# A change to a kernel

A Trainium2 kernel in raw Bass. Each change is traced through the code before it is run; then its result is given, and at the end why.

## The inputs

From the reference program:

~~~python
D_MODEL = 1024
BATCH = 1
SEQ = 256
DEPTH = 1
D_MIX = D_MODEL
D_CONV = D_MIX // 2
CONV_GROUPS = 8
CONV_GROUP_DIM = D_CONV // CONV_GROUPS
CONV_WIDTH = 3
GDN_HEADS = 4
GDN_HEAD_DIM = (D_MIX - D_CONV) // GDN_HEADS
GDN_WIDTH = GDN_HEADS * GDN_HEAD_DIM
GDN_CONV_WIDTH = 4
GDN_CHUNK = 64
D_FF = 2816
NORM_EPS = 1e-6
D_IN_PROJ = 3 * D_CONV + 4 * GDN_WIDTH + 2 * GDN_HEADS
CONV_DIM = 1024
CONV_KERNEL = 31
N_HEADS = 8
QK_NOPE_DIM = 128
QK_ROPE_DIM = 64
V_HEAD_DIM = 128
Q_LORA_RANK = 384
KV_LORA_RANK = 256
ROPE_THETA = 10000.0
Q_BLOCK = 128
D_FF_2 = 4 * D_MODEL
N_BRANCHES = 2
EPS = 1e-6
IN_WIDTHS = (2 * CONV_DIM, Q_LORA_RANK, KV_LORA_RANK, QK_ROPE_DIM, N_BRANCHES * D_MODEL)
IN_DIM = sum(IN_WIDTHS)
IN_SPLIT = tuple(int(v) for v in np.cumsum(IN_WIDTHS)[:-1])
_drawn_inputs = setup_inputs
def setup_inputs(seed=0):
    out = dict(first_inputs(seed))
    for name, value in second_inputs(seed + 1).items():
        if name != "x":
            out[name + "_2"] = value
    return out
def setup_inputs(seed=0):
    import zlib
    import numpy as np
    out = dict(_drawn_inputs(seed))
    spreads = {}
    factors = {'gdn_A_log': 3.783,
     'gdn_dt_bias': 8.0,
     'gdn_out_norm': 3.848,
     'ffn2_norm': 3.378,
     'b_ada_2': 3.886,
     'g_pre_mix_2': 7.503,
     'g_post_mix_2': 8.0,
     'g_pre_mlp_2': 8.0,
     'g_post_mlp_2': 8.0,
     'conv_b_2': 52.902,
     'conv_norm_g_2': 7.974,
     'conv_norm_b_2': 64.0,
     'q_norm_g_2': 8.0,
     'kv_norm_g_2': 8.0}
    for name, (base, spread) in spreads.items():
        noise = np.random.default_rng([zlib.crc32(name.encode()), seed]).standard_normal(out[name].shape)
        drawn = base * np.exp(spread * noise) if base else spread * noise
        out[name] = __import__('jax').numpy.asarray(drawn.astype(out[name].dtype))
    for name, factor in factors.items():
        out[name] = (out[name] * factor).astype(out[name].dtype)
    return out
~~~

## The kernel

This version passes the check below. Parts that the changes do not touch are left out, as marked.

~~~python
from contextlib import ExitStack
import numpy as np
import concourse.bass as bass
from concourse import mybir
F32 = mybir.dt.float32
F32R = mybir.dt.float32r
BF16 = mybir.dt.bfloat16
I32 = mybir.dt.int32
ACT = mybir.ActivationFunctionType
ALU = mybir.AluOpType
AX_X = mybir.AxisListType.X
P = 128
T = 256
D = 1024
KT = D // P
EPS = 1e-6
D_FF = 2816
FF_STEPS = D_FF // 256
D_CONV = 512
HEADS = 4
DH = 128
CH = 128
UNITS = HEADS * (T // CH)
LEVELS = 7
# ... lines 25 to 27 left out
NH = 8
NOPE = 128
ROPE = 64
Q_LAT = 384
KV_LAT = 256
D_MLP = 4096
# ... lines 34 to 54 stand in the diff
                      (0, "ffn2_norm", 8), (0, "final_norm", 8), (0, "conv_short_w", 12), (0, "gdn_conv_w", 48),
                      (1, "g_pre_mix_2", 8), (1, "g_post_mix_2", 8), (1, "g_pre_mlp_2", 8), (1, "g_post_mlp_2", 8),
                      (1, "conv_b_2", 8), (1, "conv_norm_g_2", 8), (1, "conv_norm_b_2", 8), (1, "q_norm_g_2", 3),
                      (1, "kv_norm_g_2", 2), (1, "c_2", 8), (1, "b_ada_2", 48)):
    VECS[_name] = (_g, _rows[_g])
    _rows[_g] += _n
_rows[2] = _rows[3] = 124
STAGE_ROWS = tuple(_rows)
# ... lines 63 to 69 left out
    swap = np.zeros((P, P))
# ... lines 71 to 101 left out
    restart = np.ones((8, T))
# ... lines 103 to 114 left out
    def ffn(name):
        plan.extend([(name + "_gate", 0), (name + "_up", 0)])
        for k in range(1, FF_STEPS):
            plan.extend([(name + "_gate", k), (name + "_up", k), (name + "_down", k - 1)])
        plan.append((name + "_down", FF_STEPS - 1))
# ... lines 120 to 157 left out
PLAN = slab_plan()
# ... lines 159 to 165 left out
    phase, step = PLAN[s]
# ... lines 167 to 183 left out
    def sync(self):
        self.engine.wait_ge(self.semaphore, self.n)
def slab_floats(s):
    phase, step = PLAN[s]
# ... lines 188 to 192 left out
def two_blocks(nc, a):
    with ExitStack() as ctx:
        def sem(name):
            return ctx.enter_context(nc.semaphore(name))
        def sb(name, shape, dt=F32, where=ctx):
            return where.enter_context(nc.sbuf_tensor(name, shape, dt))
        con = sb("con", [P, N_CONST])
        raw = sb("raw", [P, SLOTS, SLAB])
        wh = sb("wh", [P, SLOTS, SLAB], F32R)
        wl = sb("wl", [P, SLOTS, SLAB], F32R)
        resid = sb("resid", [P, KT, T])
# ... lines 204 to 210 stand in the diff
        rstd = sb("rstd", [P, T])
        std = sb("std", [P, T])
        zero = sb("zero", [1, 512], BF16)
        fh = sb("fh", [P, 2, T], F32R)
        fl = sb("fl", [P, 2, T], F32R)
        hid = sb("hid", [P, 4, 2 * T])
        a_log = sb("a_log", [4, 2])
        ipos = sb("ipos", [P, T], I32)
        g_cum = sb("g_cum", [4, T])
        beta_row = sb("beta_row", [4, T])
        att_col = sb("att_col", [P, 16])
        with ExitStack() as first:
            work1 = sb("work1", [P, 17600], where=first)
# ... lines 224 to 230 stand in the diff
            return con[0:rows, C[name]:C[name] + width]
        ident, ones = const("ident", P), const("ones", P)
        eps = const("eps", 1)
        def col(name, t, rows=P):
# ... lines 235 to 241 left out
        def spread(ap, n):
            return ap.unsqueeze(1).to_broadcast([ap.shape[0], n, ap.shape[1]])
# ... lines 244 to 250 left out
        def tiles(ap, n):
            return ap.rearrange("p (n t) -> p n t", n=n)
# ... lines 253 to 255 left out
        t_mat, tt_mat, x_mat = (w_qkvp[:, n * 1024:(n + 1) * 1024] for n in range(3))
# ... lines 257 to 285 left out
        qn = tiles(w_qn, KT)
# ... lines 287 to 293 left out
        kr_raw = w2(T)
        kr = w2(T)
        cosines = w2(T)
        sines = w2(T)
        stage = tiles(lt_mat[:, 0:512], 4)
# ... lines 299 to 308 left out
        def S(name):
            name = SHARED.get(name, (name, 0))[0]
            if name not in named:
                named[name] = sem("s_" + name)
            return named[name]
        def at(name, count):
            return S(name), count + SHARED.get(name, (name, 0))[1]
        slot_loaded = [sem(f"slot{i}_loaded") for i in range(SLOTS)]
# ... lines 317 to 323 left out
        rows = {n: w.rearrange("(k p) n -> p k n", p=P) for n, w in dram.items()}
# ... lines 325 to 329 left out
        def _(sp):
# ... lines 331 to 333 left out
            def free(s):
                if not isinstance(s, int) or s >= SLOTS:
                    sp.wait_ge(low_done, s - SLOTS + 1)
            def wide(s, slot_of, w, c0):
                free(s)
                sp.dma_start(slot(slot_of, KT), rows[w][:, :, bass.ds(c0, 256)]).then_inc(slot_loaded[slot_of % SLOTS], 16)
# ... lines 340 to 349 stand in the diff
                    wide(s + 1, s + 1, w_in, D_FF + 256 * k)
                    deep(s + 2, s + 2, w_out, k - 1)
                with sp.Fori(0, FF_STEPS - start) as i:
                    s = s0 + 3 * start - 1
# ... lines 354 to 359 stand in the diff
            ffn("ffn1", "ffn1_w_in", "ffn1_w_out", 2)
            for n, c0 in enumerate(MIX_COL):
                s = FIRST["mix"] + n
                if n == MIX_AB:
                    free(s)
                    dst = raw[:, s % SLOTS, 0:KT * P].rearrange("p (k m) -> p k m", k=KT)
                    for m, c in ((0, 3584), (32, 3588)):
                        sp.dma_start(dst[:, :, m:m + HEADS], rows["w_mix_in"][:, :, c:c + HEADS])\
# ... lines 368 to 376 stand in the diff
                wide(s + 1, s + 1, "w_in_2", 1024 + 256 * n)
            s = FIRST["lat"]
            wide(s, s, "w_in_2", gq)
            wide(s + 1, s + 1, "w_in_2", gq + 256)
            free(s + 2)
            for m, c, n in ((0, gq + 512, 128), (128, gq + 640, ROPE), (192, gq + 640, ROPE)):
                sp.dma_start(slot(s + 2, KT)[:, :, m:m + n], rows["w_in_2"][:, :, c:c + n])\
                    .then_inc(slot_loaded[(s + 2) % SLOTS], 16)
            uq = rows["w_uq_2"].rearrange("p k (h c) -> p k h c", c=NOPE + ROPE)
            for n in range(3):
                s = FIRST["uq"] + n
                free(s)
                for k in range(3):
                    dst = slot(s, 3)[:, k, :]
                    if n < 2:
                        dst, src = dst.rearrange("p (h c) -> p h c", h=4), uq[:, k, 4 * n:4 * n + 4, 0:NOPE]
                    else:
                        dst, src = dst.rearrange("p (h c) -> p h c", h=NH), uq[:, k, :, NOPE:NOPE + ROPE]
                    sp.dma_start(dst, src).then_inc(slot_loaded[s % SLOTS], 16)
            ukv = rows["w_ukv_2"].rearrange("p k (h c) -> p k h c", c=2 * P)
            for n in range(2):
                s = FIRST["ukv"] + n
                free(s)
                for k in range(2):
                    dst = slot(s, 2)[:, k, :].rearrange("p (h c) -> p h c", h=NH)
                    sp.dma_start(dst, ukv[:, k, :, n * P:(n + 1) * P]).then_inc(slot_loaded[s % SLOTS], 16)
# ... lines 403 to 414 left out
            for tk in range(2):
                sp.wait_ge(*at("out_ready", 4 * (tk + 1)))
                sp.dma_start(out_rows[:, tk, :], upad_out[:, tk, :]).then_inc(S("stored"), 16)
            sp.wait_ge(*at("stored", 32))
        @block.gpsimd
        def _(pool):
            ps_ = Steps(pool, s_pstep)
# ... lines 422 to 439 stand in the diff
            pool.wait_ge(*at("glu", 4))
            for k in range(TAPS):
                for t in range(DVE_TILES, KT):
                    dst = conv[:, t, :] if k == 0 else tmp[:, t - DVE_TILES, :]
                    if k == 0:
                        ins = pool.tensor_scalar(dst, upad[:, t, k:k + T], tap(k, t), col("conv_b_2", t), ALU.mult, ALU.add)
                    else:
                        ins = pool.tensor_scalar(dst, upad[:, t, k:k + T], tap(k, t), 0.0, ALU.mult, ALU.add)
                ps_(ins)
                ps_.sync()
                if k:
                    ins = pool.tensor_tensor(conv[:, DVE_TILES:KT, :], conv[:, DVE_TILES:KT, :], tmp, ALU.add)
                    if k == TAPS - 1:
                        ins.then_inc(S("long_conv"), 1)
# ... lines 454 to 457 left out
        def _(act):
            st = Steps(act, s_astep)
            def cast(s):
                act.wait_ge(slot_loaded[s % SLOTS], landed(s))
                if s >= SLOTS:
                    act.wait_ge(taken, s - SLOTS + 1)
                n = slab_floats(s)
                act.activation(wh[:, s % SLOTS, 0:n], raw[:, s % SLOTS, 0:n], ACT.Copy).then_inc(high_done, 1)
            def cast_in_loop(s, i, per, count):
# ... lines 467 to 477 stand in the diff
                act.activation(dst, src, ACT.Sqrt, scale=1.0 / width, bias=eps[0:dst.shape[0], :]).then_inc(S(n + "_std"), 1)
            def ffn(name):
                s0 = FIRST[name + "_gate"]
                def silu(count):
                    act.wait_ge(*at(name + "_gate", count))
                    act.activation(hid[:, 1, :], hid[:, 0, :], ACT.Silu).then_inc(S(name + "_silu"), 1)
                def round_hidden(count):
                    act.wait_ge(*at(name + "_h", count))
# ... lines 486 to 491 stand in the diff
                    s = s0 + 2
                    cast_in_loop(s + 3, i, 3, 1)
                    silu(i + 2)
                    cast_in_loop(s + 4, i, 3, 1)
                    act.wait_ge(taken, i * 3 + (s + 3))
# ... lines 497 to 503 stand in the diff
                if name == "conv_short_w" or name == "gdn_conv_w":
                    src = src[0].rearrange("k (t p) -> (k t) p", p=P)
                elif name == "final_norm":
                    src = src.rearrange("(t p) -> t p", p=P)
                elif name == "gdn_out_norm":
# ... lines 509 to 533 stand in the diff
            for n in range(6):
                cast(s0 + n + 3)
                act.wait_ge(*at("conv4_done", 2 * (n + 1)))
                act.activation(qkv[:, 2 * n:2 * n + 2, :], qkv[:, 2 * n:2 * n + 2, :], ACT.Silu).then_inc(S("qkv_silu"), 1)
                if n < 4:
                    act.wait_ge(*at("qkv_silu", n + 1))
                    if n == 0:
                        act.wait_ge(*at("n2_stat", 1))
                    act.activation(sq[:, 2 * n:2 * n + 2, :], qkv[:, 2 * n:2 * n + 2, :], ACT.Square).then_inc(S("qk_sq"), 1)
            cast(s0 + 6 + 3)
            act.wait_ge(*at("small_loaded", 48))
            act.wait_ge(*at("ab_abs", 1))
            st(act.activation(a_log[:, 0:1], a_log[:, 0:1], ACT.Exp))
            act.activation(small[0:4, 2, :], small[0:4, 1, :], ACT.Exp).then_inc(S("ab_exp"), 1)
            act.wait_ge(*at("ab_one", 1))
            act.activation(small[0:4, 4, :], small[0:4, 3, :], ACT.Ln).then_inc(S("ab_ln"), 1)
            act.activation(beta_row[0:4, :], small[0:4, 5, :], ACT.Sigmoid).then_inc(S("beta"), 1)
            cast(s0 + 7 + 3)
# ... lines 552 to 567 left out
            act.activation(tiles(b_mat, 4)[:, :, 0:CH], g_row[:, :, CH:2 * CH], ACT.Exp).then_inc(S("g_exp"), 1)
# ... lines 569 to 596 left out
            for c in range(2):
                act.wait_ge(*at("o_mm", c + 1))
                act.activation(o_t[:, :, c * CH:(c + 1) * CH], tiles(ps[3 + 2 * c][:, :], 4), ACT.Copy).then_inc(S("o_t"), 1)
# ... lines 600 to 761 left out
        def _(dve):
# ... lines 763 to 772 left out
            def norm_in(n, gain):
                for t in range(KT):
                    dve.wait_ge(*at(n + "_xh", t + 1))
                    dve.scalar_tensor_tensor(xl[:, t, :], resid[:, t, :], col(gain, t), xh[:, t, :].bitcast(F32),
                                             ALU.mult, ALU.subtract).then_inc(S(n + "_xl"), 1)
            def inverse(n, dst, src):
                dve.wait_ge(*at(n + "_std", 1))
                dve.reciprocal(dst, src).then_inc(S(n + "_rstd"), 1)
# ... lines 781 to 783 left out
            def ffn(name, n):
                s0 = FIRST[name + "_gate"]
                def gate(s, count):
                    dve.wait_ge(taken, s + 1)
                    scaled(pair(hid[:, 0, :]), ps[4]).then_inc(S(name + "_gate"), 1)
                def up(s, count):
                    dve.wait_ge(taken, s + 1)
                    scaled(pair(hid[:, 2, :]), ps[5]).then_inc(S(name + "_up"), 1)
                def hidden(count):
                    dve.wait_ge(*at(name + "_silu", count))
                    dve.wait_ge(*at(name + "_up", count))
                    dve.tensor_tensor(hid[:, 3, :], hid[:, 1, :], hid[:, 2, :], ALU.mult).then_inc(S(name + "_h"), 1)
                def rest(count):
                    dve.wait_ge(*at(name + "_fh", count))
                    dve.tensor_tensor(fl[:, :, :], pair(hid[:, 3, :]), fh[:, :, :].bitcast(F32), ALU.subtract)\
                        .then_inc(S(name + "_fl"), 1)
                inverse(n, rstd[:, :], std[:, :])
                gate(s0, 1)
                sub(s0 + 3)
                up(s0 + 1, 1)
                sub(s0 + 4)
                hidden(1)
                rest(1)
                with dve.Fori(0, FF_STEPS - 1) as i:
                    s = s0 + 2
                    gate(i * 3 + s, i + 2)
                    sub_in_loop(s + 3, i, 3)
                    up(i * 3 + (s + 1), i + 2)
                    sub_in_loop(s + 4, i, 3)
                    hidden(i + 2)
                    rest(i + 2)
                    sub_in_loop(s + 5, i, 3)
                s = s0 + 3 * FF_STEPS - 1
                dve.wait_ge(taken, s + 1)
                for b in range(4):
                    dve.scalar_tensor_tensor(resid[:, 2 * b:2 * b + 2, :], pair(ps[b][:, :]), 0.5,
                                             resid[:, 2 * b:2 * b + 2, :], ALU.mult, ALU.add).then_inc(S(name + "_resid"), 1)
                sub(s + 3)
            dve.wait_ge(*at("x_turned", 4))
# ... lines 823 to 836 stand in the diff
            inverse("n2", rstd[:, :], std[:, :])
            s0 = FIRST["mix"]
            dve.wait_ge(*at("pads", 2))
            def evac(n, dst):
                dve.wait_ge(taken, s0 + n + 1)
                scaled(dst, ps[4 + n % 2]).then_inc(S("mix_evac"), 1)
                dve.wait_ge(*at("mix_evac", n + 1))
            for n in range(6):
                evac(n, qkvp[:, 2 * n:2 * n + 2, 3:3 + T])
                sub(s0 + n + 3)
                for k in range(4):
                    for t in (2 * n, 2 * n + 1):
                        if k == 0:
                            ins = dve.tensor_scalar(qkv[:, t, :], qkvp[:, t, 0:T], col("gdn_conv_w", t), None, ALU.mult)
                        else:
                            ins = dve.scalar_tensor_tensor(qkv[:, t, :], qkvp[:, t, k:k + T], col("gdn_conv_w", 12 * k + t),
                                                           qkv[:, t, :], ALU.mult, ALU.add)
                        if k == 3:
                            ins.then_inc(S("conv4_done"), 1)
                    if k < 3:
                        st(ins)
                        st.sync()
            dve.wait_ge(taken, s0 + MIX_AB + 1)
            dve.tensor_tensor(small[0:4, 5, :], ps[4][0:4, 0:T], rstd[0:4, :], ALU.mult)
            st(dve.tensor_tensor(small[0:4, 0, :], ps[4][32:36, 0:T], rstd[32:36, :], ALU.mult))
            st.sync()
            dve.wait_ge(*at("small_loaded", 48))
            dve.tensor_scalar(small[0:4, 0, :], small[0:4, 0, :], a_log[:, 1:2], None, ALU.add).then_inc(S("mix_evac"), 1)
            dve.wait_ge(*at("mix_evac", MIX_AB + 1))
            dve.scalar_tensor_tensor(small[0:4, 1, :], small[0:4, 0, :], -1.0, small[0:4, 0, :], ALU.mult, ALU.min).then_inc(S("ab_abs"), 1)
            sub(s0 + MIX_AB + 3)
            dve.wait_ge(*at("ab_exp", 1))
            dve.tensor_scalar(small[0:4, 3, :], small[0:4, 2, :], 1.0, None, ALU.add).then_inc(S("ab_one"), 1)
# ... lines 870 to 888 left out
            dve.tensor_tensor_scan(g_cum[0:4, :], const("restart", T, 4), small[0:4, 4, :], 0.0, ALU.mult, ALU.add)\
# ... lines 890 to 896 left out
            dve.tensor_scalar(small[0:8, 7, :], small[0:8, 7, :], const("qk_scale", 1, 8), None, ALU.mult).then_inc(S("qk_row"), 1)
# ... lines 898 to 936 left out
            for b in range(2):
# ... lines 938 to 940 left out
                ins.then_inc(S("short_out"), 1)
# ... lines 942 to 952 left out
            st(dve.tensor_tensor(tiles(dt_mat, UNITS), tiles(dt_mat, UNITS), spread(const("upper", P), UNITS), ALU.mult))
            st.sync()
            for b in range(2):
                dve.wait_ge(*at("at_mm", b + 1))
                ins = dve.tensor_tensor(at_mat[:, b * 512:(b + 1) * 512], ps[b][:, :], dt_mat[:, b * 512:(b + 1) * 512], ALU.mult)
            ins.then_inc(S("at_done"), 1)
# ... lines 959 to 963 left out
            for b in range(2):
                dve.wait_ge(*at("mo_xh", b + 1))
                dve.tensor_tensor(xl[:, 2 * b:2 * b + 2, :], cb[:, 2 * b:2 * b + 2, :], xh[:, 2 * b:2 * b + 2, :].bitcast(F32),
                                  ALU.subtract).then_inc(S("mo_xl"), 1)
            dve.wait_ge(*at("inv_start", 2))
            with dve.Fori(0, LEVELS) as i:
                dve.tensor_tensor(tiles(b_mat, UNITS), tiles(lt_mat, UNITS),
                                  con[:, bass.ds(i * P + C["levels"], P)].unsqueeze(1).to_broadcast([P, UNITS, P]), ALU.mult)\
# ... lines 972 to 983 left out
            dve.wait_ge(*at("v_mm", 1))
# ... lines 985 to 1002 stand in the diff
                dve.wait_ge(*at("o_spread", b + 1))
# ... lines 1004 to 1012 left out
            for n in range(4):
                s = FIRST["mix_out"] + n
                dve.wait_ge(taken, s + 1)
                dve.tensor_tensor(resid[:, 2 * n:2 * n + 2, :], pair(ps[4 + n % 2][:, :]), resid[:, 2 * n:2 * n + 2, :],
                                  ALU.add).then_inc(S("mix_resid"), 1)
                sub(s + 3)
            dve.wait_ge(*at("mix_resid", 4))
            norm_in("n3", "ffn2_norm")
            ffn("ffn2", "n3")
            dve.wait_ge(*at("ffn2_resid", 4))
# ... lines 1023 to 1028 stand in the diff
            st.sync()
            dve.tensor_tensor(kr_raw, kr_raw, rstd[:, :], ALU.mult).then_inc(S("m2"), 1)
            dve.wait_ge(*at("x2_scaled", KT))
            st(dve.tensor_tensor(resid[:, :, :], resid[:, :, :], spread(rstd[:, :], KT), ALU.mult))
            st.sync()
            inverse("g", rstd[:, :], kr)
            for t in range(KT):
                st(dve.scalar_tensor_tensor(kn[:, t, :], resid[:, t, :], mods[:, 0, t:t + 1], rstd[:, :], ALU.mult, ALU.mult))
                st.sync()
                dve.tensor_scalar(kn[:, t, :], kn[:, t, :], ada[:, t:t + 1], None, ALU.add).then_inc(S("h_f"), 1)
# ... lines 1039 to 1041 left out
            for n in range(4):
                s = FIRST["glu"] + 2 * n
                sub(s + 3)
                dve.wait_ge(*at("glu_sig", n + 1))
                dve.tensor_tensor(upad[:, 2 * n:2 * n + 2, PAD:PAD + T], pair(ps[4][:, :]), pair(hid[:, 0, :]), ALU.mult)\
                    .then_inc(S("glu"), 1)
                sub(s + 4)
            dve.wait_ge(*at("glu", 4))
            dve.wait_ge(*at("small_loaded", 48))
            c1, c2, c3 = two_pi()
            magic = 12582912.0
            lim = 3.1415925
            ang, turns = hid[:, 1, 0:T], hid[:, 1, T:2 * T]
            st(dve.tensor_copy(ang, ipos[:, :]))
            st.sync()
            st(dve.tensor_scalar(ang, ang, const("inv_freq", 1), None, ALU.mult))
            st.sync()
            for dst, quarter, shift in ((sines, 0.0, 0.0), (cosines, 0.25, float(np.float32(np.pi / 2)))):
                st(dve.tensor_scalar(turns, ang, float(np.float32(1 / (2 * np.pi))), quarter, ALU.mult, ALU.add))
# ... lines 1061 to 1065 left out
                src = ang
# ... lines 1067 to 1073 left out
                if quarter:
                    ins.then_inc(S("angles"), 1)
# ... lines 1076 to 1099 left out
            dve.tensor_tensor(lat[:, 3:5, :], lat[:, 3:5, :], spread(hid[:, 1, T:2 * T], 2), ALU.mult).then_inc(S("lat_n"), 1)
# ... lines 1101 to 1251 left out
        def _(pe):
# ... lines 1253 to 1279 left out
            def column_sums(n, src, k_tiles, out, ready, signal=True):
                pe.wait_ge(*at(*ready))
                for k in range(k_tiles):
                    mm = pe.matmul(out, ones, src(k), start=(k == 0), stop=(k == k_tiles - 1), skip_group_check=True)
                if signal:
# ... lines 1285 to 1290 stand in the diff
                column_sums(n, lambda k: sq[:, k, :], KT, ps[6][:, 0:T], (n + "_sq", 1))
# ... lines 1292 to 1297 stand in the diff
                    pe.wait_ge(*at(name + "_gate", i + 1))
                    wide(i * 3 + s, ps[4], xh, xl, slab=s)
                    pe.wait_ge(*at(name + "_up", i + 1))
# ... lines 1301 to 1315 stand in the diff
                for t in (2 * b, 2 * b + 1):
                    for tk in range(2):
# ... lines 1318 to 1325 stand in the diff
                if n >= 2:
                    pe.wait_ge(*at("mix_evac", n - 1))
                wide(s0 + n, ps[4 + n % 2], xh, xl, m_tiles=1 if n == MIX_AB else 2, **kw)
            mix(0, tile_ready="n2_xl", tile_base=one)
            column_sums("n2", lambda k: sq[:, k, :], KT, ps[6][:, 0:T], ("n2_sq", 1))
            for n in range(1, 9):
                mix(n)
            def row_sums(n, name, count, ready):
                pe.wait_ge(*at(*ready))
                sel = const(name, 8 * count).rearrange("p (t r) -> p t r", r=8)
                for t in range(count):
                    mm = pe.matmul(ps[0][0:8, 0:T], sel[:, t, :], sq[:, t, :], start=(t == 0), stop=(t == count - 1),
                                   skip_group_check=True)
                mm.then_inc(S(n + "_stat"), 1)
            def spread_rows(n, name, src, count, k_rows, banks=0):
                sel = const(name, P * count, k_rows).rearrange("p (t m) -> p t m", m=P)
                for t in range(count):
                    mm = pe.matmul(ps[banks + t // 2][:, (t % 2) * T:(t % 2 + 1) * T], sel[:, t, :], src,
                                   start=(t % 2 == 0), stop=True, skip_group_check=True)
                    if t % 2:
                        mm.then_inc(S(n), 1)
            pe.wait_ge(*at("ffn1_resid", 4))
            row_sums("qk", "row_of", 8, ("qk_sq", 4))
            mix(9)
            pe.wait_ge(*at("qk_row", 1))
            spread_rows("qk_spread", "row_sel", small[0:8, 7, :], 8, 8)
# ... lines 1352 to 1391 left out
            for u in range(UNITS):
# ... lines 1393 to 1408 stand in the diff
            pe.wait_ge(*at("inv_start", 2))
# ... lines 1410 to 1423 stand in the diff
            mm.then_inc(S("v_mm"), 1)
            for h in range(HEADS):
                mm = pe.matmul(unit(ps[1], h), unit(k_be, h), unit(tt_mat, HEADS + h), start=(h == 0), stop=True,
                               skip_group_check=True)
# ... lines 1428 to 1443 left out
            for h in range(HEADS):
                pe.matmul(unit(ps[5], h), unit(state, h), q_n[:, h, CH:2 * CH], start=(h == 0), stop=False, skip_group_check=True)
                mm = pe.matmul(unit(ps[5], h), unit(v_new, HEADS + h), unit(at_mat, HEADS + h), start=False, stop=True,
                               skip_group_check=True)
# ... lines 1448 to 1455 left out
                wide(FIRST["mix_out"] + n, ps[4 + n % 2], xh, xl, "mo_xl" if n == 0 else None, lambda k: k // 2 + 1)
            pe.wait_ge(*at("mix_resid", 3))
            ffn("ffn2", "n3", ("mix_resid", 4))
            column_sums("f", lambda k: kn[:, k, :], KT, ps[6][:, 0:T], ("f_sq", 1))
            column_sums("f", lambda k: qn[:, k, :], KT, ps[7][:, 0:T], ("f_sq", 2))
            for n in range(4):
                s = FIRST["glu"] + 2 * n
                if n:
                    pe.wait_ge(*at("glu", n))
# ... lines 1465 to 1481 left out
            pe.matmul(ps[7][:, 0:T], swap, kr_raw, start=True, stop=True).then_inc(S("kr_swap"), 1)
# ... lines 1483 to 1509 left out
            for b in range(2):
                pe.matmul(pair(ps[6 + b][:, :]), swap, qr_raw[:, 2 * b:2 * b + 2, :], start=True, stop=True).then_inc(S("q_swap"), 1)
# ... lines 1512 to 1616 left out
~~~

## The check

Each version is built for the chip and then run in the instruction-level simulator with its race detector on. The run must end, and the outputs must be finite and agree with the reference within bounds. A version can fail by a data race, a semaphore race, a deadlock, NaN or inf, wrong values, a read of memory that it has not written, or a refusal by the build. The simulator fills memory that was never written with NaN and refuses most reads of bytes that still belong to an earlier tile. The race detector takes semaphore waits and drains, with what follows from them, as order. Queue order serves between TensorE's matmuls and transposes, except in the row-tile case below; on another engine it does not order a compute instruction's write after an earlier compute instruction's read, whatever the distance. It also counts as data races, when nothing orders them, two engines on one PSUM bank and 32-partition quadrant, reads included; two matmuls from different row tiles of one tiling mode into one bank and quadrant; and two Pool instructions in which different Q7 cores both read or both write the same 16 partitions, the cores being counted from each operand's start partition. A wait on an engine's compute instruction covers its earlier compute instructions. Most reads of SBUF or PSUM bytes last written under another tensor's name are refused, padding included.

## Change 1, to the kernel above

~~~diff
--- before.py
+++ after.py
@@ -34,21 +34,23 @@
 MLP_STEPS = D_MLP // 256
 POOL_TILES = 3
 DVE_TILES = KT - POOL_TILES
+N_VEC_0 = 8
 N_VEC = 21
 ATT_SCALE = float((NOPE + ROPE) ** -0.5)
 SLOTS = 3
 SLAB = 2048
-ADA_SLAB = 1024
 ADA_TILES = 6 * KT
+ADA_STEPS = ADA_TILES // 2
+ADA_MIX = 4
 _at = 0
 C = {}
-for _name, _width in (("ident", P), ("ones", P), ("swap", P), ("upper", P), ("levels", LEVELS * P),
+for _name, _width in (("ident", P), ("ones", P), ("eps", 1), ("inv_freq", 1), ("qk_scale", 1), ("half_pi", 1), ("swap", P), ("upper", P), ("levels", LEVELS * P),
                       ("causal", 3 * P), ("row_of", 64), ("grp_row_of", 32), ("row_sel", 8 * P),
-                      ("grp_sel", 4 * P), ("restart", T), ("inv_freq", 1), ("eps", 1), ("qk_scale", 1),
-                      ("half_pi", 1)):
+                      ("grp_sel", 4 * P), ("restart", T)):
     C[_name] = _at
     _at += _width
 N_CONST = _at
+N_CONST_FIRST = C["swap"]
 VECS = {}
 _rows = [0, 0, 0, 0]
 for _g, _name, _n in ((0, "ffn1_norm", 8), (0, "mix_norm", 8), (0, "conv_out_norm", 4), (0, "gdn_out_norm", 1),
@@ -204,7 +206,8 @@
         xh = sb("xh", [P, KT, T], F32R)
         xl = sb("xl", [P, KT, T], F32R)
         vec = sb("vec", [P, 4, P])
-        ada_raw = sb("ada_raw", [P, 2, ADA_SLAB])
+        ada_raw = sb("ada_raw", [P, KT, 256])
+        ada_sum = sb("ada_sum", [P, 256])
         ada = sb("ada", [P, ADA_TILES])
         mods = sb("mods", [P, 4, KT])
         c_act = sb("c_act", [P, KT])
@@ -224,7 +227,7 @@
         yh = sb("yh", [P, KT, T], F32R)
         yl = sb("yl", [P, KT, T], F32R)
         work2 = sb("work2", [P, 13560])
-        pt_mem = ada_raw[:, :, :].rearrange("p a b -> p (a b)")
+        pt_mem = ada_raw[:, :, :].rearrange("p k m -> p (k m)")
         pool_mem = pt_mem[:, 6 * P:6 * P + POOL_TILES * T]
         ps = [ctx.enter_context(nc.psum_tensor(f"ps{i}", [P, 512], F32)) for i in range(8)]
         def const(name, width, rows=P):
@@ -340,10 +343,15 @@
             def deep(s, slot_of, w, step):
                 free(s)
                 sp.dma_start(slot(slot_of, 2), rows[w][:, bass.ds(step * 2, 2), :]).then_inc(slot_loaded[slot_of % SLOTS], 16)
+            def modulation(step):
+                if not isinstance(step, int) or step:
+                    sp.wait_ge(*at("ada_free", step))
+                sp.dma_start(ada_raw[:, :, :], rows["w_ada_2"][:, :, bass.ds(step * 256, 256)]).then_inc(S("ada_loaded"), 16)
             def ffn(name, w_in, w_out, start):
                 s0 = FIRST[name + "_gate"]
                 wide(s0, s0, w_in, 0)
                 wide(s0 + 1, s0 + 1, w_in, D_FF)
+                modulation(0 if name == "ffn1" else FF_STEPS - 1 + ADA_MIX)
                 for k in range(1, start):
                     s = s0 + 3 * k - 1
                     wide(s, s, w_in, 256 * k)
@@ -354,6 +362,7 @@
                     wide(s + i * 3, s, w_in, i * 256 + 256 * start)
                     wide(s + 1 + i * 3, s + 1, w_in, i * 256 + (D_FF + 256 * start))
                     deep(s + 2 + i * 3, s + 2, w_out, i + (start - 1))
+                    modulation(i + (1 if name == "ffn1" else FF_STEPS + ADA_MIX))
                 s = s0 + 3 * FF_STEPS - 1
                 deep(s, s, w_out, FF_STEPS - 1)
             sp.dma_start(sq.rearrange("p (a b) t -> p a (b t)", a=2), x_rows).then_inc(S("x_loaded"), 16)
@@ -368,9 +377,12 @@
                             .then_inc(slot_loaded[s % SLOTS], 16)
                 else:
                     wide(s, s, "w_mix_in", c0)
+                if n % 4 == 3:
+                    modulation(FF_STEPS - 1 + n // 4)
+            modulation(FF_STEPS - 1 + 3)
             for n in range(4):
                 wide(FIRST["mix_out"] + n, FIRST["mix_out"] + n, "w_mix_out", 256 * n)
-            ffn("ffn2", "ffn2_w_in", "ffn2_w_out", 1)
+            ffn("ffn2", "ffn2_w_in", "ffn2_w_out", 2)
             for n in range(4):
                 s = FIRST["glu"] + 2 * n
                 wide(s, s, "w_in_2", 256 * n)
@@ -422,18 +434,31 @@
             pool.memset(zero[:, :], 0.0).then_inc(S("zero"), 1)
             pool.memset(qkvp[:, :, 0:3], 0.0).then_inc(S("pads"), 1)
             pool.memset(mpad[:, :, 0:2], 0.0).then_inc(S("pads"), 1)
-            for n in range(2):
-                pool.dma_start(ada_raw[:, n, :].rearrange("p (k m) -> p k m", k=KT),
-                               rows["w_ada_2"][:, :, n * P:(n + 1) * P]).then_inc(S(f"ada{n}_loaded"), 16)
+            pool.wait_ge(*at("x_in", 4))
+            pool.dma_start(con[:, N_CONST_FIRST:], a["table"][:, N_CONST_FIRST:]).then_inc(S("con_rest"), 16)
+            pool.wait_ge(*at("c_act", 1))
+            def modulation(step):
+                flat = ada_raw[:, :, :].rearrange("p k m -> p (k m)")
+                pool.wait_ge(*at("ada_loaded", step * 16 + 16))
+                pool.tensor_tensor(ada_raw[:, :, :], ada_raw[:, :, :], c_act[:, :].unsqueeze(2).to_broadcast([P, KT, 256]),
+                                   ALU.mult).then_inc(S("ada_part"), 1)
+                pool.wait_ge(*at("ada_part", step * 3 + 1))
+                pool.tensor_tensor(flat[:, 0:1024], flat[:, 0:1024], flat[:, 1024:2048], ALU.add).then_inc(S("ada_part"), 1)
+                pool.wait_ge(*at("ada_part", step * 3 + 2))
+                pool.tensor_tensor(flat[:, 0:512], flat[:, 0:512], flat[:, 512:1024], ALU.add).then_inc(S("ada_part"), 1)
+                pool.wait_ge(*at("ada_part", step * 3 + 3))
+                if not isinstance(step, int) or step:
+                    pool.wait_ge(*at("ada_taken", step))
+                pool.tensor_tensor(ada_sum[:, :], flat[:, 0:256], flat[:, 256:512], ALU.add).then_inc(S("ada_free"), 1)
+            modulation(0)
+            with pool.Fori(0, FF_STEPS - 2) as i:
+                modulation(i + 1)
+            pool.wait_ge(*at("con_rest", 16))
             pool.wait_ge(*at("conv4_done", 12))
             for m in (t_mat, tt_mat):
                 pool.tensor_copy(tiles(m, UNITS), spread(ident, UNITS)).then_inc(S("inv_start"), 1)
-            with pool.Fori(0, ADA_TILES // 2 - 1) as i:
-                for n in range(2):
-                    pool.wait_ge(*at("ada_taken", i * 2 + (n + 1)))
-                    pool.dma_start(ada_raw[:, n, :].rearrange("p (k m) -> p k m", k=KT),
-                                   rows["w_ada_2"][:, :, bass.ds(i * 256 + (2 + n) * P, P)])\
-                        .then_inc(S(f"ada{n}_loaded"), 16)
+            with pool.Fori(0, ADA_STEPS - (FF_STEPS - 1)) as i:
+                modulation(i + (FF_STEPS - 1))
             pool.wait_ge(*at("ffn2_resid", 4))
             pool.memset(upad[:, :, 0:PAD], 0.0).then_inc(S("upads"), 1)
             tmp = tiles(work_pool[:, :], POOL_TILES)
@@ -467,11 +492,13 @@
                 act.wait_ge(slot_loaded[s % SLOTS], i * (16 * count) + landed(s))
                 act.wait_ge(taken, i * per + (s - SLOTS + 1))
                 act.activation(wh[:, s % SLOTS, :], raw[:, s % SLOTS, :], ACT.Copy).then_inc(high_done, 1)
-            def norm_in(n, ready, gain):
+            def norm_in(n, ready, gain, before_squares=None):
                 for t in range(KT):
                     if t % 2 == 0:
                         act.wait_ge(*at(ready, t // 2 + 1))
                     act.activation(xh[:, t, :], resid[:, t, :], ACT.Copy, scale=col(gain, t)).then_inc(S(n + "_xh"), 1)
+                if before_squares:
+                    before_squares()
                 act.activation(sq[:, :, :], resid[:, :, :], ACT.Square).then_inc(S(n + "_sq"), 1)
             def root(n, src, dst, width):
                 act.wait_ge(*at(n + "_stat", 1))
@@ -486,6 +513,10 @@
                     act.activation(fh[:, :, :], pair(hid[:, 3, :]), ACT.Copy).then_inc(S(name + "_fh"), 1)
                 cast(s0 + 3)
                 silu(1)
+                if name == "ffn1":
+                    g, r = VECS["c_2"]
+                    act.wait_ge(*at("vec", 2))
+                    act.activation(c_act[:, :], vec[:, g, r:r + KT], ACT.Silu).then_inc(S("c_act"), 1)
                 cast(s0 + 4)
                 round_hidden(1)
                 with act.Fori(0, FF_STEPS - 1) as i:
@@ -497,7 +528,7 @@
                     round_hidden(i + 2)
                     cast_in_loop(s + 5, i, 3, 1)
                 cast(s0 + 3 * FF_STEPS + 2)
-            act.dma_start(con[:, :], a["table"]).then_inc(S("con"), 16)
+            act.dma_start(con[:, 0:N_CONST_FIRST], a["table"][:, 0:N_CONST_FIRST]).then_inc(S("con"), 16)
             n_vec = 0
             for name, (g, r) in VECS.items():
                 src = a[name]
@@ -509,25 +540,21 @@
                     src = src
                 else:
                     src = src.rearrange("a (t p) -> (a t) p", p=P)
-                act.dma_start(stage[r:r + src.shape[0], g, :], src).then_inc(S("vec_loaded"), 16)
+                act.dma_start(stage[r:r + src.shape[0], g, :], src).then_inc(S(f"vec{g}_loaded"), 16)
                 n_vec += 1
             taps = a["conv_w_2"][0].rearrange("k (t p) -> (k t) p", p=P)
             for g in range(2):
-                act.dma_start(stage[0:124, 2 + g, :], taps[g * 124:(g + 1) * 124, :]).then_inc(S("vec_loaded"), 16)
+                act.dma_start(stage[0:124, 2 + g, :], taps[g * 124:(g + 1) * 124, :]).then_inc(S("vec1_loaded"), 16)
                 n_vec += 1
             assert n_vec == N_VEC
             act.dma_start(a_log[:, 0:1], a["gdn_A_log"].rearrange("a h -> h a")).then_inc(S("small_loaded"), 16)
             act.dma_start(a_log[:, 1:2], a["gdn_dt_bias"].rearrange("a h -> h a")).then_inc(S("small_loaded"), 16)
             act.dma_start(ipos[:, :], a["positions_2"].to_broadcast([P, T])).then_inc(S("small_loaded"), 16)
-            for s in range(SLOTS):
-                cast(s)
-            act.wait_ge(*at("con", 16))
             act.wait_ge(*at("vec", 1))
-            norm_in("n1", "x_in", "ffn1_norm")
+            norm_in("n1", "x_in", "ffn1_norm", lambda: (cast(0), cast(1)))
+            cast(2)
             root("n1", ps[6][:, 0:T], std[:, :], D)
             ffn("ffn1")
-            g, r = VECS["c_2"]
-            act.activation(c_act[:, :], vec[:, g, r:r + KT], ACT.Silu).then_inc(S("c_act"), 1)
             norm_in("n2", "ffn1_resid", "mix_norm")
             root("n2", ps[6][:, 0:T], std[:, :], D)
             s0 = FIRST["mix"]
@@ -823,14 +850,16 @@
             for b in range(4):
                 dve.tensor_copy(resid[:, 2 * b:2 * b + 2, :], pair(ps[4 + b][:, :])).then_inc(S("x_in"), 1)
             dve.wait_ge(*at("vec_turned", 1))
-            for g in range(4):
-                ins = dve.tensor_copy(vec[:, g, 0:STAGE_ROWS[g]], ps[0][:, g * P:g * P + STAGE_ROWS[g]])
-            ins.then_inc(S("vec"), 1)
+            dve.tensor_copy(vec[:, 0, 0:STAGE_ROWS[0]], ps[0][:, 0:STAGE_ROWS[0]]).then_inc(S("vec"), 1)
             dve.wait_ge(*at("vec", 1))
+            dve.wait_ge(*at("x_in", 4))
+            norm_in("n1", "ffn1_norm")
             for s in range(SLOTS):
                 sub(s)
-            dve.wait_ge(*at("x_in", 4))
-            norm_in("n1", "ffn1_norm")
+            dve.wait_ge(*at("vec_turned", 2))
+            for g in range(1, 4):
+                ins = dve.tensor_copy(vec[:, g, 0:STAGE_ROWS[g]], ps[1][:, g * P:g * P + STAGE_ROWS[g]])
+            ins.then_inc(S("vec"), 1)
             ffn("ffn1", "n1")
             dve.wait_ge(*at("ffn1_resid", 4))
             norm_in("n2", "mix_norm")
@@ -985,18 +1014,6 @@
             dve.tensor_copy(v_new[:, 0:512], ps[0][:, :]).then_inc(S("v_new"), 1)
             dve.wait_ge(*at("v_mm", 2))
             dve.tensor_copy(v_new[:, 512:1024], ps[4][:, :]).then_inc(S("v_new"), 1)
-            dve.wait_ge(*at("ada_taken", ADA_TILES))
-            g, r = VECS["b_ada_2"]
-            st(dve.tensor_tensor(ada[:, :], ps[7][:, 0:ADA_TILES], vec[:, g, r:r + ADA_TILES], ALU.add))
-            st.sync()
-            def vecs(name):
-                g, r = VECS[name]
-                return vec[:, g, r:r + KT]
-            dve.scalar_tensor_tensor(mods[:, 0, :], ada[:, 8:16], 1.0, vecs("g_pre_mix_2"), ALU.add, ALU.mult)
-            dve.tensor_tensor(mods[:, 1, :], ada[:, 16:24], vecs("g_post_mix_2"), ALU.mult)
-            dve.scalar_tensor_tensor(mods[:, 2, :], ada[:, 32:40], 1.0, vecs("g_pre_mlp_2"), ALU.add, ALU.mult)
-            st(dve.tensor_tensor(mods[:, 3, :], ada[:, 40:48], vecs("g_post_mlp_2"), ALU.mult))
-            st.sync()
             inverse("o", small[0:8, 7, :], small[0:8, 6, :])
             dve.wait_ge(*at("gz_silu", 2))
             for b in range(2):
@@ -1023,6 +1040,18 @@
             dve.wait_ge(*at("f_sq", 1))
             for t in range(KT):
                 dve.tensor_scalar(resid[:, t, :], resid[:, t, :], col("final_norm", t), None, ALU.mult).then_inc(S("x2_scaled"), 1)
+            dve.wait_ge(*at("ada_taken", ADA_STEPS))
+            g, r = VECS["b_ada_2"]
+            st(dve.tensor_tensor(ada[:, :], ps[7][:, 0:ADA_TILES], vec[:, g, r:r + ADA_TILES], ALU.add))
+            st.sync()
+            def vecs(name):
+                g, r = VECS[name]
+                return vec[:, g, r:r + KT]
+            dve.scalar_tensor_tensor(mods[:, 0, :], ada[:, 8:16], 1.0, vecs("g_pre_mix_2"), ALU.add, ALU.mult)
+            dve.tensor_tensor(mods[:, 1, :], ada[:, 16:24], vecs("g_post_mix_2"), ALU.mult)
+            dve.scalar_tensor_tensor(mods[:, 2, :], ada[:, 32:40], 1.0, vecs("g_pre_mlp_2"), ALU.add, ALU.mult)
+            st(dve.tensor_tensor(mods[:, 3, :], ada[:, 40:48], vecs("g_post_mlp_2"), ALU.mult))
+            st.sync()
             inverse("f", rstd[:, :], std[:, :])
             dve.wait_ge(*at("f_stat", 2))
             st(dve.tensor_tensor(kr_raw, ps[7][:, 0:T], rstd[:, :], ALU.mult))
@@ -1285,6 +1314,12 @@
                     mm.then_inc(S(n + "_stat"), 1)
             def one(k):
                 return k + 1
+            def modulate(step):
+                pe.wait_ge(*at("ada_free", step + 1))
+                for m in range(2):
+                    mm = pe.matmul(ps[7][:, bass.ds(step * 2 + m, 1)], ada_sum[:, m * P:(m + 1) * P], ones[:, 0:1], start=True,
+                                   stop=True, skip_group_check=True)
+                mm.then_inc(S("ada_taken"), 1)
             def ffn(name, n, prev_free):
                 s0 = FIRST[name + "_gate"]
                 wide(s0, ps[4], xh, xl, n + "_xl", one)
@@ -1292,6 +1327,8 @@
                 if prev_free:
                     pe.wait_ge(*at(*prev_free))
                 wide(s0 + 1, ps[5], xh, xl)
+                if name == "ffn1":
+                    pe.wait_ge(*at("vec", 2))
                 clear_sums()
                 with pe.Fori(0, FF_STEPS - 1) as i:
                     s = s0 + 2
@@ -1301,15 +1338,11 @@
                     wide(i * 3 + (s + 1), ps[5], xh, xl, slab=s + 1)
                     pe.wait_ge(*at(name + "_fl", i + 1))
                     deep(i * 3 + (s + 2), slab=s + 2)
+                    modulate(i + (0 if name == "ffn1" else FF_STEPS - 1 + ADA_MIX))
                 pe.wait_ge(*at(name + "_fl", FF_STEPS))
                 deep(s0 + 3 * FF_STEPS - 1)
             pe.wait_ge(*at("con", 16))
             pe.wait_ge(*at("zero", 1))
-            pe.wait_ge(*at("vec_loaded", 16 * N_VEC))
-            for g in range(4):
-                n = STAGE_ROWS[g]
-                mm = pe.transpose(ps[0][:, g * P:g * P + n], stage[0:n, g, :], ident[0:n, 0:n])
-            mm.then_inc(S("vec_turned"), 1)
             pe.wait_ge(*at("x_loaded", 16))
             xin = sq.rearrange("p (a b) t -> p a (b t)", a=2)
             for b in range(4):
@@ -1318,8 +1351,15 @@
                         mm = pe.transpose(ps[4 + b][:, (t % 2) * T + tk * P:(t % 2) * T + (tk + 1) * P],
                                           xin[:, tk, t * P:(t + 1) * P], ident)
                 mm.then_inc(S("x_turned"), 1)
+            pe.wait_ge(*at("vec0_loaded", 16 * N_VEC_0))
+            n = STAGE_ROWS[0]
+            pe.transpose(ps[0][:, 0:n], stage[0:n, 0, :], ident[0:n, 0:n]).then_inc(S("vec_turned"), 1)
+            pe.wait_ge(*at("vec1_loaded", 16 * (N_VEC - N_VEC_0)))
+            for g in range(1, 4):
+                n = STAGE_ROWS[g]
+                mm = pe.transpose(ps[1][:, g * P:g * P + n], stage[0:n, g, :], ident[0:n, 0:n])
+            mm.then_inc(S("vec_turned"), 1)
             pe.wait_ge(*at("x_in", 4))
-            pe.wait_ge(*at("vec", 1))
             ffn("ffn1", "n1", None)
             s0 = FIRST["mix"]
             def mix(n, **kw):
@@ -1393,16 +1433,8 @@
                 mm = pe.transpose(unit(ps[4 + u // 4], u % 4), chan(k_n, u), ident)
                 if u % 4 == 3:
                     mm.then_inc(S("k_turned"), 1)
-            def modulate(tile, n):
-                pe.wait_ge(*at(f"ada{n}_loaded", 8 * (tile - n) + 16))
-                w = ada_raw[:, n, :].rearrange("p (k m) -> p k m", k=KT)
-                for k in range(KT):
-                    mm = pe.matmul(ps[7][:, bass.ds(tile, 1)], w[:, k, :], c_act[:, k:k + 1], start=(k == 0),
-                                   stop=(k == KT - 1), skip_group_check=True)
-                mm.then_inc(S("ada_taken"), 1)
-            pe.wait_ge(*at("c_act", 1))
-            for t in range(6):
-                modulate(t, t % 2)
+            for n in range(ADA_MIX):
+                modulate(FF_STEPS - 1 + n)
             pe.wait_ge(*at("at_done", 1))
             pe.wait_ge(*at("k_nat", 8))
             pe.wait_ge(*at("v_nat", 8))
@@ -1410,14 +1442,10 @@
             with pe.Fori(0, LEVELS) as i:
                 pe.wait_ge(*at("inv_b", i + 1))
                 per_unit(0, "inv_x", lambda u: unit(b_mat, u), lambda u: unit(t_mat, u))
-                for n in range(3):
-                    modulate(i * 6 + (6 + n), n % 2)
                 pe.wait_ge(*at("inv_xv", i + 1))
                 pe.wait_ge(*at("inv_xa", i + 1))
                 per_unit(2, "inv_y", lambda u: unit(tt_mat, u), lambda u: unit(x_mat, u))
                 per_unit(4, "inv_y", lambda u: unit(x_mat, u), lambda u: unit(tt_mat, u))
-                for n in range(3, 6):
-                    modulate(i * 6 + (6 + n), n % 2)
             pe.wait_ge(*at("inv_t", 4 * LEVELS))
             for h in range(HEADS):
                 mm = pe.matmul(unit(ps[0], h), unit(tt_mat, h), unit(v_beta, h), start=(h == 0), stop=True, skip_group_check=True)
~~~

### Trace

1. The hunks in order.
- Constants: `ADA_STEPS` = 24, `ADA_MIX` = 4, `N_VEC_0` = 8. `con` is reordered, with its second part starting at `C["swap"]`.
- Buffers: `ada_raw` becomes [P, 8, 256] and `ada_sum` [P, 256] is added. `pt_mem` is the same flat view.
- SP: `modulation(step)` loads 256 columns, waits `ada_free`, increments `ada_loaded`, and is placed in ffn1, the mix loop and ffn2. ffn2 now has start 2.
- Pool: a DMA for `con_rest`, then multiply and fold steps using `ada_part`, `ada_taken`, `ada_free`. Ten steps stand before `conv4_done`, the rest after it.
- ACT: a hook before the squares, `c_act` moved into ffn1, `con` split, `vec0_loaded` and `vec1_loaded`, and the casts moved.
- DVE: `vec` is copied in two parts from ps[0] and ps[1]. The `ada`/`mods` block moves after `x2_scaled`.
- PE: `modulate` uses two one-column matmuls into ps[7]. The transposes are reordered, and the modulations move out of the inverse loop.

2. Vector counts. Group 0 holds ffn1_norm, mix_norm, conv_out_norm, gdn_out_norm, ffn2_norm, final_norm, conv_short_w and gdn_conv_w, which is 8. Group 1 holds 11 names plus 2 tap DMAs, which is 13 = 21 - 8. Both full-count waits are right. In ps[1], g = 3 ends at column 384 + 124 = 508, inside the bank.

3. Does ACT read `eps` in `root("n1")` without its former wait on `con`? The root waits `n1_stat`, produced by PE after `pe.wait_ge(*at("con", 16))`. `eps` lies below `C["swap"]`, so it is in the first DMA. This closes.

4. Can `clear_sums()` overwrite ps[0] or ps[1] while DVE copies `vec`? PE waits `vec` 2 in front of it. The second increment follows DVE's copies, so this closes. ACT's `c_act` also waits `vec` 2, and DVE reaches that after `norm_in` and `sub(0..2)`, whose casts come earlier on ACT. There is no cycle here.

5. Step totals. SP in ffn1 issues step 0, then `Fori(0, 9)` gives 1..9. The mix slab columns cover 3584/256 = 14 wide slabs plus the AB slab, so n = 3, 7, 11 give steps 10, 11, 12, and 13 follows the loop. ffn2 gives 14, then 15..23. The total is 24. Pool: 1 + 9 + 14 = 24. PE: 10 + 4 + 10 = 24. The totals agree, leaving the interleaving to test.

6. ffn1 interleaving. SP trip 0 issues slabs 5, 6, 7, then step 1 behind `ada_free` 1. Pool step 0 needs `ada_loaded` 16 and `c_act` 1, and both arrive. PE trip 0 needs slabs 2, 3, 4, which are issued, and `ada_free` 1. Trip 4: SP waits `ada_free` 5 having issued up to slab 19. Pool step 4 needs `ada_taken` 4, from PE trip 3, which uses slabs up to 13. Trip 8: SP waits `ada_free` 9 with slabs to 31 issued. Pool step 8 needs `ada_taken` 8, from PE trip 7, slabs to 25. The loop runs.

7. Pool data order. Each fold waits the preceding `ada_part` count, 3·step + 1, 2, 3. The write of `ada_sum` waits `ada_taken` step, and the next DMA into `ada_raw` waits `ada_free` step. These close the reuse of both buffers, including order between Q7 cores.

8. Mix interleaving. At n = 3 SP calls `modulation(10 + 0)`, waiting `ada_free` 10, meaning Pool steps 0..9. These are the steps before the `conv4_done` wait, and the last needs `ada_taken` 9 from PE trip 8. SP passes and loads step 10, then issues slabs mix+4, +5, +6 and +7.

9. At n = 7 SP calls `modulation(FF_STEPS - 1 + n // 4)` = `modulation(11)`. It waits `ada_free` 11, so Pool must finish step 10. Where does Pool do step 10? Only in the second loop, `modulation(i + (FF_STEPS - 1))`, which stands after `pool.wait_ge(*at("conv4_done", 12))`. SP therefore holds slab mix+8 until `conv4_done` reaches 12.

10. Can `conv4_done` reach 12 without slab mix+8? DVE increments it twice per n at k == 3, so n = 0..4 gives 10. At n = 5 the order is `evac(5, ...)`, then `sub(s0 + n + 3)` = `sub(s0 + 8)`, then the four taps. The sub needs ACT's rounded copy of slab mix+8; the body of `sub` is left out, but it makes the low part from `raw` and `wh`. ACT at n = 5 runs `cast(s0 + n + 3)` = `cast(s0 + 8)`, and its first line is `act.wait_ge(slot_loaded[s % SLOTS], landed(s))`. The body of `landed` is left out as well, but it must count that slab's DMA.

11. Does anything else load slab mix+8? The mix loop sets `s = FIRST["mix"] + n`, and only n = 8 issues it, after the n = 7 modulation. The cycle is: SP at `ada_free` 11, Pool at `conv4_done` 12, DVE at `sub(s0 + 8)`, ACT at `cast(s0 + 8)`, and back to SP. An offset from `SHARED` would shift wait counts by earlier increments and would not remove this dependency.

12. Could the cycle depend on timing? Step 10 always stands behind the `conv4_done` wait in Pool's program, and DVE and ACT follow their own program order. Every schedule reaches it.

13. Remaining places. `con_rest` is waited on only by Pool in the printed lines, while PE reads `row_of` in `row_sums` and `row_sel` in `spread_rows`. Does a printed wait order these behind the second DMA? `qk_sq` does not carry it; left-out lines could. These reads follow `mix(8)` in PE's program, and `mix(8)` needs the blocked slab, so the halt comes first. The moved `mods` block waits `ada_taken` 24 before reading ps[7], and the later `kr` work on ps[7] is not reached either.

14. Weighing: the four-engine cycle in the mix phase is certain on every schedule and stands ahead of the possible `con_rest` race. In ffn1 no earlier failure was found. The forecast is a hang with SP waiting for `ada_free` 11.

Verdict before the run: it deadlocks (chance of passing: 4 in 100).

### Result

The version was refused by the build.

~~~text
AssertionError: ran out of SBUF while allocating tensor work1 (dt.float32[128, 17600]); need 70400B, have 69632B (base=159712, top=229344)
  line 1643, in kernel: two_blocks(nc, aps)
  line 226, in two_blocks: work1 = sb("work1", [P, 17600], where=first)
  line 200, in sb: return where.enter_context(nc.sbuf_tensor(name, shape, dt))
~~~

## Trying a fix

The message says that `work1`, 17600 floats or 70400 bytes per partition, meets 69632 free bytes, 768 too few. `ada_raw` keeps 2048 floats; the new `ada_sum = sb("ada_sum", [P, 256])` took 1024 bytes. Later, `yh`, `yl` and `work2` need 70624, so all but 32 of those bytes must return. Leaving the last fold in `ada_raw` does that, if the next load waits for `ada_taken`. Steps 9 to 12 of the trace hold: SP must issue slab mix+8 before Pool's step 10 finishes, so steps 11 to 13 load after three `mix_out` slabs. Two more printed slips need mending: only Pool waits `con_rest`, although PE reads `row_of`, and DVE reads ps[7] after `x2_scaled`, which likely releases PE's second `f` sums into that bank.

~~~diff
--- before.py
+++ after.py
@@ -208,5 +208,4 @@
         vec = sb("vec", [P, 4, P])
         ada_raw = sb("ada_raw", [P, KT, 256])
-        ada_sum = sb("ada_sum", [P, 256])
         ada = sb("ada", [P, ADA_TILES])
         mods = sb("mods", [P, 4, KT])
@@ -346,5 +345,5 @@
             def modulation(step):
                 if not isinstance(step, int) or step:
-                    sp.wait_ge(*at("ada_free", step))
+                    sp.wait_ge(*at("ada_taken", step))
                 sp.dma_start(ada_raw[:, :, :], rows["w_ada_2"][:, :, bass.ds(step * 256, 256)]).then_inc(S("ada_loaded"), 16)
             def ffn(name, w_in, w_out, start):
@@ -378,9 +377,11 @@
                 else:
                     wide(s, s, "w_mix_in", c0)
-                if n % 4 == 3:
-                    modulation(FF_STEPS - 1 + n // 4)
-            modulation(FF_STEPS - 1 + 3)
+                if n == 3:
+                    modulation(FF_STEPS - 1)
             for n in range(4):
                 wide(FIRST["mix_out"] + n, FIRST["mix_out"] + n, "w_mix_out", 256 * n)
+                if n == 2:
+                    for m in range(1, ADA_MIX):
+                        modulation(FF_STEPS - 1 + m)
             ffn("ffn2", "ffn2_w_in", "ffn2_w_out", 2)
             for n in range(4):
@@ -448,7 +449,5 @@
                 pool.tensor_tensor(flat[:, 0:512], flat[:, 0:512], flat[:, 512:1024], ALU.add).then_inc(S("ada_part"), 1)
                 pool.wait_ge(*at("ada_part", step * 3 + 3))
-                if not isinstance(step, int) or step:
-                    pool.wait_ge(*at("ada_taken", step))
-                pool.tensor_tensor(ada_sum[:, :], flat[:, 0:256], flat[:, 256:512], ALU.add).then_inc(S("ada_free"), 1)
+                pool.tensor_tensor(flat[:, 0:256], flat[:, 0:256], flat[:, 256:512], ALU.add).then_inc(S("ada_free"), 1)
             modulation(0)
             with pool.Fori(0, FF_STEPS - 2) as i:
@@ -1039,6 +1038,4 @@
             dve.wait_ge(*at("ffn2_resid", 4))
             dve.wait_ge(*at("f_sq", 1))
-            for t in range(KT):
-                dve.tensor_scalar(resid[:, t, :], resid[:, t, :], col("final_norm", t), None, ALU.mult).then_inc(S("x2_scaled"), 1)
             dve.wait_ge(*at("ada_taken", ADA_STEPS))
             g, r = VECS["b_ada_2"]
@@ -1053,4 +1050,6 @@
             st(dve.tensor_tensor(mods[:, 3, :], ada[:, 40:48], vecs("g_post_mlp_2"), ALU.mult))
             st.sync()
+            for t in range(KT):
+                dve.tensor_scalar(resid[:, t, :], resid[:, t, :], col("final_norm", t), None, ALU.mult).then_inc(S("x2_scaled"), 1)
             inverse("f", rstd[:, :], std[:, :])
             dve.wait_ge(*at("f_stat", 2))
@@ -1318,5 +1317,5 @@
                 pe.wait_ge(*at("ada_free", step + 1))
                 for m in range(2):
-                    mm = pe.matmul(ps[7][:, bass.ds(step * 2 + m, 1)], ada_sum[:, m * P:(m + 1) * P], ones[:, 0:1], start=True,
+                    mm = pe.matmul(ps[7][:, bass.ds(step * 2 + m, 1)], ada_raw[:, 0, m * P:(m + 1) * P], ones[:, 0:1], start=True,
                                    stop=True, skip_group_check=True)
                 mm.then_inc(S("ada_taken"), 1)
@@ -1362,4 +1361,5 @@
             pe.wait_ge(*at("x_in", 4))
             ffn("ffn1", "n1", None)
+            pe.wait_ge(*at("con_rest", 16))
             s0 = FIRST["mix"]
             def mix(n, **kw):
~~~

Without `ada_sum` the space returns to that of the passing version. Load, fold and matmul form one chain through `ada_loaded`, `ada_free` and `ada_taken`, and the totals stay at 24. Every mix slab and three `mix_out` slabs are issued before SP waits for PE's step 10. The risks are left-out lines: an offset in `SHARED`, a use of ps[7] between ffn1 and the inverse, or a later reader whose order the moved waits changed. A pass is somewhat likelier than not. Chance of passing: 62 in 100.

The patched version passed the check.

The pass confirms that the allocations fit and that the patched order ends with right values; it was not run on a chip. The patch cures the space fault by storage reuse. It gives up the next load's overlap with PE's matmuls, moves steps 11 and 12 out of the mix loop, and moves step 13 from just behind that loop to behind the third `mix_out` slab. No run tested the mix, `con_rest` and ps[7] edits alone. The ps[7] reason and the second stack's space sum rest partly on left-out lines.

## Why change 1 failed

The rule that decides is that all tensors live together must fit in a partition's usable bytes. The message's base is where the earlier tensors end, so `work1` must fit between it and the top. The Trainium skill's SBUF page gives the same scale: 224 KiB per partition less 16 KiB of scratch, or 212992 B. Before the change a margin of 256 B protected `work1`. Reordering the constants left `N_CONST` at 3684, so that part of the change cost no space.

On a chip. The build refuses this version, so no program exists and nothing reaches a chip.

The trace in hindsight. No step summed SBUF. Step 1 listed `ada_sum` and moved on, assuming it fitted. The tensors printed up to `att_col` total 143160 B unpadded. With `work1` that is 213560 B, already several hundred bytes above the usable space of about 208 KiB; without `ada_sum` it is 212536 B, which fits.

The cycle of steps 9 to 11 follows from the printed order, with the left-out bodies of `landed` and `sub` taken to do what their use implies, but no run reached it. Step 14 ranked it first although a build refusal precedes any execution. The patched version has no such cycle: SP issues every mix slab before it loads step 11.

Step 13's `con_rest` doubt was sound on the printed lines, and the patched version answers it with a wait on PE after ffn1.

On ps[7], step 13 named only the later `kr` work and missed the `f` sums. `column_sums("f", ...)` writes `ps[7][:, 0:T]`, which covers the 48 `ada` columns, and no printed wait puts that after DVE's moved read. This is a likely fault, not run. The patched version reads the columns before `x2_scaled`; that this orders the sums rests on left-out lines.

To carry over. When a change adds an on-chip tensor beside a large fixed work area, add up every printed allocation in bytes against the usable partition size before tracing semaphores; here 1024 B exceeded a spare of 256 B.
